# A change to a kernel

A Trainium2 kernel in raw Bass. Each change is traced through the code before it is run; then its result is given, and at the end why.

## The inputs

From the reference program:

~~~python
D_MODEL = 1024
BATCH = 1
SEQ = 256
DEPTH = 1
N_META = 16
D_SSD = D_MODEL
D_CONF = D_MODEL
D_MIX = D_SSD + D_CONF
SSD_HEADDIM = 64
SSD_HEADS = D_SSD // SSD_HEADDIM
SSD_GROUPS = 4
SSD_HPG = SSD_HEADS // SSD_GROUPS
SSD_STATE = 128
SSD_CONV = 4
SSD_CHUNK = 128
D_XBC = D_SSD + 2 * SSD_GROUPS * SSD_STATE
CONF_KERNEL = 31
D_IN = D_SSD + D_XBC + SSD_HEADS + 2 * D_CONF
PEER_HEADS = 8
PEER_NKEYS = 128
PEER_EXPERTS = PEER_NKEYS * PEER_NKEYS
PEER_DKEY = 256
PEER_TOPK = 16
PEER_BLOCK = 256
EPS = 1e-5
DEPTH_2 = 2
CHUNK = 64
Q_BLOCK = 128
N_MIXERS = 3
NEG_INF = -1e30
REL_BUCKETS = 32
REL_MAX_DIST = 128
REL_HEADS = 16
D_FF = 2816
A_HEADS = 8
A_HD = 64
A_VD = 2 * A_HD
B_HEADS = 16
B_Q_RANK = 256
B_KV_RANK = 256
B_VD = 64
IDX_HEADS = 8
IDX_DIM = 64
TOPK_MAX = 256
C_Q_HEADS = 16
C_KV_HEADS = 2
C_GROUP = C_Q_HEADS // C_KV_HEADS
C_HD = 64
WINDOW = 128
WINDOW_CHUNKS = -(-WINDOW // CHUNK)
C_BEHIND = WINDOW_CHUNKS * CHUNK
_drawn_inputs = setup_inputs
def setup_inputs(seed=0):
    out = dict(first_inputs(seed))
    for name, value in second_inputs(seed + 1).items():
        if name != "x":
            out[name + "_2"] = value
    return out
def setup_inputs(seed=0):
    import zlib
    import numpy as np
    out = dict(_drawn_inputs(seed))
    spreads = {}
    factors = {'ssd_D': 2.938, 'conf_ln_b': 2.92, 'b_q_norm_2': 8.0}
    for name, (base, spread) in spreads.items():
        noise = np.random.default_rng([zlib.crc32(name.encode()), seed]).standard_normal(out[name].shape)
        drawn = base * np.exp(spread * noise) if base else spread * noise
        out[name] = __import__('jax').numpy.asarray(drawn.astype(out[name].dtype))
    for name, factor in factors.items():
        out[name] = (out[name] * factor).astype(out[name].dtype)
    return out
~~~

## The kernel

This version passes the check below. Parts that the changes do not touch are left out, as marked.

~~~python
from contextlib import ExitStack
import numpy as np
import concourse.bass as bass
from concourse import mybir
F32 = mybir.dt.float32
F32R = mybir.dt.float32r
BF16 = mybir.dt.bfloat16
U32 = mybir.dt.uint32
ALU = mybir.AluOpType
ACT = mybir.ActivationFunctionType
AX = mybir.AxisListType.X
P = 128
# ... lines 13 to 70 left out
for _name, _n in [("ident", P), ("mean_d", P), ("ones", P), ("mean_256", P), ("mean_64", P),
                  ("mean_128", P), ("upper", P), ("later", P), ("causal", P), ("iota", P), ("iota_8", 16), ("eps", 2)]:
# ... lines 73 to 75 left out
def shape_constants():
# ... lines 77 to 89 left out
    put("iota_8", np.broadcast_to(8 * np.arange(16), (P, 16)))
# ... lines 91 to 103 left out
def build(nc, a, out):
# ... lines 105 to 107 left out
    with ExitStack() as ctx:
# ... lines 109 to 112 left out
        with nc.sbuf_tensor("router", [P, KD * T], F32) as router:
            pass
        with nc.sbuf_tensor("hot_keys_2", [P, 2, 8, P], F32) as hot_b:
            pass
        h = sb("h", [P, KD, T])
        with nc.sbuf_tensor("high_digit", [P, P, 16], F32) as high_digit:
            with nc.sbuf_tensor("diff", [P, 2, 8, P], F32) as diff:
# ... lines 120 to 122 left out
        with nc.sbuf_tensor("hots", [P, KD * T], F32) as hots:
            pass
        with nc.sbuf_tensor("hid_parts", [P, 4, SEQ], F32R) as hid_parts:
            pass
        sq = sb("sq", [P, KD, T])
        rstd = sb("rstd", [P, T])
        std = sb("std", [P, T])
        with nc.sbuf_tensor("ring_lo", [P, RING, SLOT], F32R) as ring_lo:
# ... lines 131 to 140 left out
        def C(name, n=P):
            return con[:, CON[name]:CON[name] + n]
# ... lines 143 to 159 left out
        def bc(v, axis, n):
            shape = list(v.shape)
            shape.insert(axis, n)
            return v.unsqueeze(axis).broadcast_to(shape)
# ... lines 164 to 175 left out
        dve_step = sem("dve_step")
# ... lines 177 to 179 left out
            def link(ins):
                count[0] += 1
                ins.then_inc(step, 1)
                eng.wait_ge(step, count[0])
# ... lines 184 to 195 left out
        slot_t = sb("slot_t", [P, 3, SEQ])
        onehot = slot_t[0:BUCKETS, :, :].rearrange("p a t -> p (a t)")[:, 0:REL]
        rel_w = slot_t[0:BUCKETS, :, :].rearrange("p a t -> p (a t)")[:, REL:REL + HEADS]
        with nc.sbuf_tensor("mixer_part", [P, P * SEQ - REL - 2 * KD * HEADS], F32):
            with nc.sbuf_tensor("w_dt_hi", [P, KD, HEADS], F32R) as w_dt_hi:
                with nc.sbuf_tensor("w_dt_lo", [P, KD, HEADS], F32R) as w_dt_lo:
                    pass
        with nc.sbuf_tensor("before", [P, GATED_AT], F32):
            with nc.sbuf_tensor("gated_hi", [P, FF_CHUNKS, T], F32R) as gated_hi:
                with nc.sbuf_tensor("gated_lo", [P, FF_CHUNKS, T], F32R) as gated_lo:
                    with nc.sbuf_tensor("o_hi", [P, KD, T], F32R) as o_hi:
                        with nc.sbuf_tensor("o_lo", [P, KD, T], F32R) as o_lo:
                            with nc.sbuf_tensor("w_heads_hi", [P, KD, 8], F32R) as w_heads_hi:
                                with nc.sbuf_tensor("w_heads_lo", [P, KD, 8], F32R) as w_heads_lo:
# ... lines 210 to 241 left out
        tap_sums = slot_t[:, 0:2, :].rearrange("p a t -> p (a t)")
        VECTOR_TILES, POOL_TILES = (0, 1, 2, 3, 6, 7), (4, 5)
        POOL_STEPS = CONF_TAPS // 2 + 1
        xdtd = Carve(sq[:, :, :].rearrange("p k t -> p (k t)"), KD * T)(2, D)
# ... lines 246 to 334 left out
        slots_ready = sem("slots_ready")
        hot_dve, hot_act, hot_diff, hot_abs = [
            sem(n) for n in ("hot_dve", "hot_act", "hot_diff", "hot_abs")]
# ... lines 338 to 376 left out
        def column(row, tok):
            if isinstance(tok, int):
                return slot_t[:, row, tok:tok + 1]
            return slot_t[:, row, bass.ds(tok, 1)]
# ... lines 381 to 450 left out
        def _(pe):
# ... lines 452 to 475 left out
            def summed_stats(norm, c0):
                pe.wait_ge(sq_sum, (KD - 1) * (SUMMED[norm] + 1))
                nc.tensor.matmul(ps[:, 4, c0:T], C("mean_d"), sq[:, 0, c0:T], start=True, stop=True).then_inc(stat_ready, 1)
# ... lines 479 to 517 left out
            for k in range(KD // 2):
                pe.wait_ge(sq_pair, k + 1)
                last = nc.tensor.matmul(ps[:, 4, 0:T], C("mean_d"), sq[:, 2 * k, :], start=k == 0, stop=k == KD // 2 - 1)
# ... lines 521 to 544 left out
            def cumulate():
                pe.wait_ge(dt_sums, 4)
                for c, (t0, n) in enumerate(CHUNKS):
                    r = dt_tok[0:n, c, HEADS:2 * HEADS]
                    a0 = c * 3 * HEADS
                    nc.tensor.matmul(ps[0:n, 4, a0:a0 + HEADS], C("upper")[0:n, 0:n], r, start=True, stop=True)
                    nc.tensor.matmul(ps[0:n, 4, a0 + HEADS:a0 + 2 * HEADS], C("later")[0:n, 0:n], r, start=True, stop=True)
                    last = nc.tensor.matmul(ps[:, 4, a0 + 2 * HEADS:a0 + 3 * HEADS], C("ones")[0:n, :], r, start=True, stop=True)
# ... lines 553 to 582 left out
            def decay_rows(i):
# ... lines 584 to 593 left out
                for r in range(4):
                    nc.tensor.matmul(ps[:, 5 + i % 2, r * P:(r + 1) * P],
                                     dta_rows[:, c - 1, (4 * g + r) * P:(4 * g + r + 1) * P], C("upper"),
# ... lines 597 to 642 left out
            def conf_mean(i):
# ... lines 644 to 647 left out
                return nc.tensor.matmul(ps[:, 3, 0:SEQ], C("mean_d"), conf[:, (VECTOR_TILES + POOL_TILES)[i], :],
# ... lines 649 to 653 left out
            for j in range(KD):
                pe.wait_ge(gsq_done, j + 1)
                g = j // 2
                last = nc.tensor.matmul(ps[0:GROUPS, 6, 0:SEQ], group_mean[:, GROUPS - 1 - g:2 * GROUPS - 1 - g], sq[:, j, META:T],
# ... lines 658 to 683 left out
            for k in range(KD):
                pe.wait_ge(csq_done, k + 1)
                last = nc.tensor.matmul(ps[:, 4, 0:SEQ], C("mean_d"), hid_sq(k), start=k == 0, stop=k == KD - 1)
# ... lines 687 to 714 left out
            for n in range(SEQ // 8):
                b = n % 2
                pe.wait_ge(hot_dve, n + 1)
# ... lines 718 to 752 left out
            def ffn1_first(u0, bank_out, hi, lo):
                n = 8 * NORM["ffn1"]
                def final_sums(k):
# ... lines 756 to 758 left out
                    nc.tensor.matmul(ps[:, 5, 0:SEQ], C("mean_d"), sq[:, k, META:T], start=k == 0, stop=k == KD - 1)
                    return nc.tensor.matmul(ps[:, 4, META:T], weight_1[:, k:k + 1].broadcast_to([P, P]), sq[:, k, META:T],
                                            start=k == 0, stop=k == KD - 1)
                pe.wait_ge(h_ready, 2)
                for k in range(KD):
                    nc.tensor.matmul(ps[:, 4, 0:META], C("mean_d"), meta_sq[:, k, :], start=k == 0, stop=k == KD - 1)
# ... lines 765 to 784 left out
            def qk_square_sum(i):
                pe.wait_ge(qk_sq, i + 1)
                nc.tensor.matmul(ps[0:2 * HEADS, 5, 0:T], pair_mean[:, 2 * (HEADS - 1 - i):2 * (HEADS - 1 - i) + 2 * HEADS],
                                 sq[:, i % 8, :], start=i == 0, stop=i == HEADS - 1).then_inc(head_stat, 1)
# ... lines 789 to 859 left out
            def o_square_sum(i):
# ... lines 861 to 863 left out
                last = nc.tensor.matmul(ps[0:KD, 2, 0:T], head_mean[:, KD - 1 - i:2 * KD - 1 - i], sq[:, i, :],
# ... lines 865 to 878 left out
            nc.tensor.matmul(ps[:, 2, 0:2], C("ones")[0:64, :], small[0:64, 0, 0:2], start=True, stop=True).then_inc(lam_mm, 1)
# ... lines 880 to 929 left out
            def lat_sum(i):
# ... lines 931 to 933 left out
                for k in range(2):
                    last = nc.tensor.matmul(ps[:, 4, 0:T], C("mean_256"), sq[:, 2 * i + k, :], start=k == 0, stop=k == 1)
# ... lines 936 to 970 left out
            nc.tensor.matmul(ps[:, 4, 0:T], C("mean_64"), sq[:, 4, :], start=True, stop=True).then_inc(lat_stat, 1)
# ... lines 972 to 985 left out
            def q_square_sum(hd):
# ... lines 987 to 989 left out
                nc.tensor.matmul(ps[0:HEADS, 4, 0:SEQ], q_mean[:, HEADS - 1 - hd:2 * HEADS - 1 - hd], sq[:, 2 * hd % 8, 0:SEQ],
# ... lines 991 to 1072 left out
        def _(dve):
# ... lines 1074 to 1131 left out
            for k in range(KD // 2):
                dve.wait_ge(sq_ready, 2 * k + 2)
                V_.tensor_tensor(sq[:, 2 * k, :], sq[:, 2 * k, :], sq[:, 2 * k + 1, :], ALU.add).then_inc(sq_pair, 1)
# ... lines 1135 to 1171 left out
            link(V_.tensor_scalar(R(6), R(4), 1.0, None, ALU.is_equal))
# ... lines 1173 to 1206 left out
            def copy_dt():
# ... lines 1208 to 1211 left out
                for c in range(2):
                    V_.tensor_copy(dta_rows[:, c, :].rearrange("p (h l) -> p h l", l=P),
                                   bc(dt_tok[:, 1 + c, HEADS:2 * HEADS], 2, P)).then_inc(dta_spread, 1)
# ... lines 1215 to 1219 left out
            def scale_x(c):
                n = CHUNKS[c][1]
                for half in range(2):
                    dve.wait_ge(turned, (3 * c if c < 2 else 6) + half + 1)
                    V_.tensor_tensor(xdt[0:n, c, half * 512:(half + 1) * 512].rearrange("p (h d) -> p h d", d=64),
                                     ps[0:n, 5 + half, :].rearrange("p (h d) -> p h d", d=64),
                                     bc(dt_tok[0:n, c, half * 8:half * 8 + 8], 2, 64), ALU.mult).then_inc(xdt_done, 1)
            def keep_state(c):
                dve.wait_ge(state_mm, c + 1)
                for half in range(2):
# ... lines 1230 to 1232 left out
                    else:
                        link(V_.tensor_tensor(dst.rearrange("p (h d) -> p h d", d=64),
                                              state[:, 0, half * 512:(half + 1) * 512].rearrange("p (h d) -> p h d", d=64),
                                              bc(cum[:, 1, 2 * HEADS + 8 * half:2 * HEADS + 8 * half + 8], 2, 64), ALU.mult))
# ... lines 1237 to 1239 left out
            def decay_in(i):
# ... lines 1241 to 1245 left out
                for r in range(4):
                    ins = V_.scalar_tensor_tensor(dst[:, r, :], ps[:, 5 + i % 2, r * P:(r + 1) * P], cum[:, c, 4 * g + r:4 * g + r + 1],
                                                  C("causal"), ALU.add, ALU.add)
                ins.then_inc(dec_in, 1)
            def decay_out(i):
                dve.wait_ge(dec_done, i + 1)
                dst = dec_l[:, i % 2, :].rearrange("p (r l) -> p r l", l=P)
                V_.tensor_tensor(dst, dst, bc(ps[:, (7, 3)[i % 2], 0:P], 1, 4), ALU.mult).then_inc(m_done, 1)
# ... lines 1254 to 1309 left out
            for e in range(16):
# ... lines 1311 to 1313 left out
                if e < KD:
                    V_.scalar_tensor_tensor(sq[:, e, META:T], h[:, e, META:T], V("norm_ffn", e), rstd[:, META:T],
                                            ALU.mult, ALU.mult).then_inc(xn_raw, 1)
            dve.wait_ge(xn_raw, KD)
            for k in range(KD):
                link(V_.tensor_copy(hw_hi[:, k, META:T], sq[:, k, META:T]))
                V_.tensor_tensor(hw_lo[:, k, META:T], sq[:, k, META:T], hw_hi[:, k, META:T].bitcast(F32),
                                 ALU.subtract).then_inc(xn_ready, 1)
            def top16(values, places, src):
                for r in range(2):
                    v, ix = values[:, 8 * r:8 * r + 8], places[:, 8 * r:8 * r + 8]
                    step(V_.max(v, src))
                    step(V_.max_index(ix, v, src))
                    if r == 0:
                        step(V_.match_replace(src, v, src, TAKEN))
            def lookup(dst, place, table, pick):
                step(V_.tensor_tensor(pick, bc(place, 2, TOPK), bc(C("iota", TOPK), 1, TOPK), ALU.is_equal))
                step(V_.tensor_tensor(pick, pick, bc(table, 1, TOPK), ALU.mult))
                step(V_.tensor_reduce(dst, pick, AX, ALU.add))
            results, ahead = [0], [2]
            def step(ins):
                link(ins)
                results[0] += 1
                if results[0] % 4 == 0 and ahead[0] < RING * SAFE + 2:
                    low("down", ahead[0])
                    ahead[0] += 1
            dve.wait_ge(xn_ready, KD)
            dve.wait_ge(h_spilled, 16)
            link(V_.memset(zeros, 0.0))
            for t in range(2):
                dve.wait_ge(s_done, 4 * t + 4)
                for hd in range(PEER_HEADS):
                    for half in range(2):
                        top16(top_v[:, half, :], top_i[:, half, :], scores[:, t, 2 * hd + half, :])
                    step(V_.tensor_copy(top_f[:, :, :], top_i[:, :, :]))
                    step(V_.tensor_tensor(cand, bc(top_v[:, 0, :], 2, TOPK), bc(top_v[:, 1, :], 1, TOPK), ALU.add))
                    span = slice(hd * TOPK, (hd + 1) * TOPK)
                    top16(gate[:, t, span], top_a[:, 0, :], cand.rearrange("p a b -> p (a b)"))
                    step(V_.tensor_scalar(top_a[:, 1, :], top_a[:, 0, :], 15, None, ALU.bitwise_and))
                    step(V_.tensor_scalar(top_a[:, 0, :], top_a[:, 0, :], 4, None, ALU.logical_shift_right))
                    step(V_.tensor_copy(pos_f[:, :, :], top_a[:, :, :]))
                    lookup(exp_1[:, t, span], pos_f[:, 0, :], top_f[:, 0, :], pick_a)
                    lookup(exp_2[:, t, span], pos_f[:, 1, :], top_f[:, 1, :], pick_b)
            g3 = gate.rearrange("p t (h k) -> p (t h) k", k=TOPK)
            less = cand.rearrange("p a b -> p (a b)")
            g_in = less.rearrange("p (g k) -> p g k", k=TOPK)
            link(V_.tensor_tensor(g_in, g3, g3[:, :, 0:1].broadcast_to([P, TOPK, TOPK]), ALU.subtract))
            V_.tensor_copy(g3, g_in).then_inc(gate_in, 1)
            low_u = less.bitcast(U32).rearrange("p (t s) -> p t s", s=P)
            dve.wait_ge(gate_in, 1)
            link(V_.tensor_copy(low_u, exp_2))
            link(V_.tensor_scalar(low_u, low_u, 7, None, ALU.bitwise_and))
            link(V_.tensor_copy(exp_low, low_u))
            link(V_.tensor_tensor(exp_high, exp_2, exp_low, ALU.subtract))
            assert ahead[0] <= RING * TURN_AT - 2
            while ahead[0] < RING * TURN_AT - 2:
                low("down", ahead[0])
                ahead[0] += 1
            dve.wait_ge(gate_exp, 1)
            sums = gsum.rearrange("p t h -> p (t h)")
            link(V_.tensor_reduce(sums, g3, AX, ALU.add))
            link(V_.reciprocal(sums, sums))
            V_.tensor_tensor(g3, g3, bc(sums, 2, TOPK), ALU.mult).then_inc(gate_in, 1)
            for s in range(4):
                low("down", RING * TURN_AT - 2 + s)
            dve.wait_ge(route_turned, 1)
            flat = slot_t.rearrange("p a t -> p (a t)")
            low_keys = std[:, 0:SEQ]
            V_.tensor_copy(flat[:, 0:512], ps[:, 4, :])
            V_.tensor_copy(flat[:, 512:768], ps[:, 5, 0:256])
            V_.tensor_copy(low_keys, ps[:, 5, 256:512]).then_inc(slots_ready, 1)
            dve.wait_ge(slots_ready, 1)
            gate_low = ps[:, 4:8, :].rearrange("p b (t k) -> p (b t) k", k=8)
            def low_digits(q):
                toks = slice(64 * q, 64 * q + 64)
                v = gate_low[:, toks, :]
                link(V_.tensor_tensor(v, bc(low_keys[:, toks], 2, 8), bc(C("iota", 8), 1, 64), ALU.is_equal))
                link(V_.tensor_tensor(v, v, bc(slot_t[:, 2, toks], 2, 8), ALU.mult))
            for q in range(4):
                low("down", RING * TURN_AT + 2 + q)
                low_digits(q)
            with dve.Fori(TURN_AT + 1, UNITS["down"] // RING) as it:
                for s in range(RING):
                    low("down", s + 2, it)
            def high_digits(q):
                at_tok = 64 * (q % 2)
                link(V_.tensor_tensor(high_digit[:, at_tok:at_tok + 64, :], bc(slot_t[:, 1, 64 * q:64 * q + 64], 2, 16),
                                      bc(C("iota_8", 16), 1, 64), ALU.is_equal))
            def one_hots(n):
                if n >= 2:
                    dve.wait_ge(gates_mm, n - 1)
                at_tok = 8 * (n % 16)
                V_.tensor_tensor(hot_b[:, n % 2, :, :].rearrange("p t (a k) -> p t a k", k=8),
                                 bc(high_digit[:, at_tok:at_tok + 8, :], 3, 8), bc(gate_low[:, 8 * n:8 * n + 8, :], 2, 16),
                                 ALU.mult).then_inc(hot_dve, 1)
            def gate_hidden(n):
                dve.wait_ge(gates_mm, n + 1)
                v = hid[:, :, 8 * n:8 * n + 8]
                b = n % 2
                V_.tensor_tensor(v, v, ps[:, 2 * b:2 * b + 2, :].rearrange("p c (t i) -> p i (c t)", i=P),
                                 ALU.mult).then_inc(gated_hid, 1)
            dve.wait_ge(unit_done, UNIT0["up"])
            high_digits(0)
            one_hots(0)
            one_hots(1)
            high_digits(1)
            for n in range(SEQ // 8):
                gate_hidden(n)
                if n in (8, 16):
                    dve.wait_ge(hot_dve, n)
                    high_digits(n // 8 + 1)
                if n + 2 < SEQ // 8:
                    one_hots(n + 2)
            def hidden_low(it, c):
                dve.wait_ge(hid_hi_done, it * 4 + (c + 1))
                b = c % PARTS
                V_.tensor_tensor(hid_parts[:, 2 + b, :], at(hid, it * 4 + c), hid_parts[:, b, :].bitcast(F32),
                                 ALU.subtract).then_inc(hid_split, 1)
            hidden_low(0, 0)
            hidden_low(0, 1)
            with dve.Fori(0, UNITS["up"] // RING - 1) as it:
                for s in range(RING):
                    low("up", s + 2, it)
                    hidden_low(it, s + 2)
            nf, g1 = (vec[:, VEC[n]:VEC[n] + KD] for n in ("norm_final", "ln_ffn1"))
            dve.wait_ge(meta_loaded, 16)
            link(V_.tensor_tensor(gain_1, nf, g1, ALU.mult))
            link(V_.scalar_tensor_tensor(weight_1, nf, 1 / D, nf, ALU.mult, ALU.mult))
            link(V_.tensor_scalar(weight_1, weight_1, EPS_2 / D, None, ALU.add))
            link(V_.memset(eps_both, EPS_1 * EPS_2))
            h_meta, scaled = h[:, :, 0:META], std[:, 0:P].rearrange("p (k t) -> p k t", t=META)
            link(V_.tensor_tensor(scaled, h_meta, bc(g1, 2, META), ALU.mult))
            link(V_.tensor_copy(hw_hi[:, :, 0:META], scaled))
            link(V_.tensor_tensor(hw_lo[:, :, 0:META], scaled, hw_hi[:, :, 0:META].bitcast(F32), ALU.subtract))
            link(V_.tensor_tensor(meta_sq, h_meta, h_meta, ALU.mult))
            for s in range(UNITS["up"] - RING, UNITS["up"]):
                low("up", s + 2)
                if s + 2 < UNITS["up"]:
                    hidden_low(0, s + 2)
            dve.wait_ge(h_back, 16)
            dve.wait_ge(unit_done, UNIT0["up"] + UNITS["up"])
            for half in range(2):
                V_.tensor_copy(y_tok[:, 1, half * 512:(half + 1) * 512], ps[:, 2 + half, :]).then_inc(y_tok_ready, 1)
            def add_y(j):
                dve.wait_ge(y_acc, j // 2 * 2 + 2)
                V_.tensor_tensor(h[:, j, META:T], ps[:, 4 + j // 2, (j % 2) * SEQ:(j % 2 + 1) * SEQ], h[:, j, META:T],
                                 ALU.add).then_inc(h_ready, 1)
            def first_lo(k):
                dve.wait_ge(hw_high, KD + k + 1)
                V_.scalar_tensor_tensor(hw_lo[:, k, META:T], h[:, k, META:T], gain_1[:, k:k + 1], hw_hi[:, k, META:T].bitcast(F32),
                                        ALU.mult, ALU.subtract).then_inc(hw_ready, 1)
            add_y(0)
            add_y(1)
            for j in range(KD):
                if j + 2 < KD:
                    add_y(j + 2)
                first_lo(j)
            h_rstd = q_a[:, 0, 0:SEQ]
            def final_norm(j):
                if j == 0:
                    dve.wait_ge(h_ready, KD + 1)
                    link(V_.reciprocal(h_rstd, h_rstd))
                V_.scalar_tensor_tensor(h[:, j, META:T], h[:, j, META:T], V("norm_final", j), h_rstd,
                                        ALU.mult, ALU.mult).then_inc(h_ready, 1)
            def ffn(f, c0, base):
                g0 = FF_CHUNKS * (f - 1)
                name = f"ffn{f}_in"
                u0 = UNIT0[name]
                low(name, 2)
                invert(f"ffn{f}", c0)
                def group(it, first):
                    for s in range(RING):
                        p = s // 2
                        dve.wait_ge(unit_done, it * 4 + (u0 + s + 1))
                        V_.tensor_tensor((up_a, up_b)[s % 2][:, p, c0:T], ps[:, s, 0:T - c0], rstd[:, c0:T],
                                         ALU.mult).then_inc(acc_free, 1)
                        if not (first and s == 0):
                            low(name, s + 2, it)
                        if f == 1 and isinstance(it, int) and it:
                            final_norm((it - 1) * RING + s)
                        if s % 2:
                            n = g0 + p + 1
                            dve.wait_ge(acc_free, it * 4 + (OUT0[name] + s + 1))
                            dve.wait_ge(silu_ready, it * 2 + n)
# ... lines 1498 to 1565 left out
            def meta_start():
# ... lines 1567 to 1571 left out
                V_.tensor_tensor(s, s, bc(meta_stat[0:META, 0, :], 2, META), ALU.subtract).then_inc(meta_sums, 1)
            def meta_end():
# ... lines 1574 to 1578 left out
                link(V_.tensor_tensor(s, s, bc(total, 2, META), ALU.mult))
# ... lines 1580 to 1741 left out
        def _(act):
            A_ = nc.scalar.activation
            def squares(norm, c0, signal, first):
                for k in range(KD):
                    act.wait_ge(signal, first + k + 1 if signal is not h_loaded else first)
                    A_(sq[:, k, c0:T], h[:, k, c0:T], ACT.Square).then_inc(sq_ready, 1)
# ... lines 1748 to 1779 left out
            A_(R(2), R(1), ACT.Abs).then_inc(dt_funcs, 1)
            act.wait_ge(dt_funcs, 1)
            A_(R(3), R(2), ACT.Exp, scale=-1.0).then_inc(dt_funcs, 1)
            A_(dt_rows[0:HEADS, 9, 0:1], V("a_log", 0, HEADS), ACT.Exp).then_inc(dt_funcs, 1)
            act.wait_ge(dt_sums, 2)
            A_(R(7), R(4), ACT.Ln).then_inc(dt_funcs, 1)
            high("xbc", 6)
            xbc_silu(0)
            xbc_silu(1)
            xbc_silu(2)
            def conf_sigmoid(j):
                act.wait_ge(unit_done, UNIT0["conf"] + 2 * j + 2)
                if j >= 2:
                    act.wait_ge(glu_done, j - 1)
                A_(sig[:, j % 2, :], ps[:, (2 * j + 1) % 3, 0:T], ACT.Sigmoid).then_inc(sig_ready, 1)
            for e in range(4, 18):
                if e >= 7:
                    high("xbc", e)
                if e >= 7:
                    xbc_silu(e - 4)
                if e == 15:
                    act.wait_ge(cum_mm, 1)
                    A_(cum[0:META, 0, HEADS:2 * HEADS], ps[0:META, 4, HEADS:2 * HEADS], ACT.Exp).then_inc(cum_exp, 1)
                    A_(cum[:, 1, HEADS:3 * HEADS], ps[:, 4, 4 * HEADS:6 * HEADS], ACT.Exp).then_inc(cum_exp, 1)
            xbc_silu(14)
            xbc_silu(15)
            made = [0]
            def tap_product(n):
                for at_step in range(made[0], min(made[0] + n, len(POOL_TILES) * POOL_STEPS)):
                    i, p = at_step // POOL_STEPS, at_step % POOL_STEPS
                    j = POOL_TILES[i]
                    if p == 0:
                        act.wait_ge(glu_done, j + 1)
                        if i == 0:
                            act.wait_ge(pads_clear, 1)
                        else:
                            act.wait_ge(tap_added, POOL_STEPS * i)
                    elif p >= 3:
                        act.wait_ge(tap_added, POOL_STEPS * i + p - 2)
                    for k in range(2 * p, min(2 * p + 2, CONF_TAPS)):
                        dst = (products[:, p % 2, :] if p else tap_sums)[:, (k % 2) * SEQ:(k % 2 + 1) * SEQ]
                        x, w = glu[:, j, META + k:META + k + SEQ], V("conf_w", j * CONF_TAPS + k)
                        if k == 0:
                            ins = A_(dst, x, ACT.Identity, bias=V("conf_b", j), scale=w)
                        else:
                            ins = A_(dst, x, ACT.Copy, scale=w)
                    ins.then_inc(tap_products, 1)
                made[0] += n
            for e in range(16):
                high("conf", e + 2)
                if e % 2:
                    conf_sigmoid(e // 2)
                if e >= 10:
                    tap_product(1)
                if 4 <= e < 6:
                    n = CHUNKS[e - 4][1]
                    act.wait_ge(turned, 3 * (e - 4) + 3)
                    A_(b_tok[0:n, e - 4, :], ps[0:n, 7, :], ACT.Copy).then_inc(btok_done, 1)
            def z_copy(e):
                act.wait_ge(unit_done, UNIT0["z"] + e + 1)
                A_(z[:, e, :], ps[:, (16 + e) % 3, 0:SEQ], ACT.Copy).then_inc(z_raw, 1)
            def row_exp(i):
                act.wait_ge(dec_in, i + 1)
                A_(dec_l[:, i % 2, :], dec_l[:, i % 2, :], ACT.Exp).then_inc(dec_done, 1)
                if i >= 2:
                    act.wait_ge(cs_done, i - 1)
                A_(ecs[:, i % 2, :], ps[:, 5 + i % 2, :], ACT.Exp).then_inc(ecs_done, 1)
            for e in range(8):
                if e < 6:
                    high("z", e + 2)
                row_exp(e)
                z_copy(e)
                tap_product(2)
            act.wait_ge(z_raw, KD)
            def gated_square(j):
                act.wait_ge(gated_y, j + 1)
                A_(sq[:, j, META:T], y[:, j, :], ACT.Square).then_inc(gsq_done, 1)
            for e in range(8):
                A_(z[:, e, :], z[:, e, :], ACT.Silu).then_inc(z_ready, 1)
                if e >= 3:
                    gated_square(e - 3)
            A_(std[:, 0:1], eps[EPS_1], ACT.Sqrt)
            for j in range(5, KD):
                gated_square(j)
            act.wait_ge(gstat, 1)
            A_(gate_std[0:GROUPS, 0, :], ps[0:GROUPS, 6, 0:SEQ], ACT.Sqrt, bias=eps[EPS_1][0:GROUPS]).then_inc(gstd_done, 1)
            tap_product(len(POOL_TILES) * POOL_STEPS - made[0])
            for k in range(KD):
                act.wait_ge(centred, k + 1)
                A_(hid_sq(k), conf[:, k, :], ACT.Square).then_inc(csq_done, 1)
            act.wait_ge(mean_mm, 2)
            A_(std[:, 0:SEQ], ps[:, 4, 0:SEQ], ACT.Sqrt, bias=eps[EPS_1]).then_inc(cstd_done, 1)
            for k in range(KD):
                act.wait_ge(ln_in, k + 1)
                A_(mix[:, KD + k, :], conf[:, k, :], ACT.Silu, bias=V("ln_b", k), scale=V("ln_g", k)).then_inc(mix_ready, 1)
            for k in range(KD):
                act.wait_ge(acc_free, OUT0["mix_out"] + k + 1)
                A_(sq[:, k, META:T], h[:, k, META:T], ACT.Square).then_inc(sq_ready, 1)
                if 5 <= k < 7:
                    high("query", k - 5)
            high("query", 2)
            root("peer", META, EPS_1)
            for e in range(1, 16):
                high("query", e + 2)
            act.wait_ge(u_saved, 16)
            for i in range(8):
                t, b = i // 4, i % 4
                act.wait_ge(s_mm, i + 1)
                A_(scores[:, t, 4 * b:4 * b + 4, :].rearrange("p j k -> p (j k)"), ps[:, 5 + i % 2, :], ACT.Copy).then_inc(s_done, 1)
            def hots_act(n):
                b = n % 2
                rows = hot_a[:, b, :, :].rearrange("p i k -> p (i k)")
                act.wait_ge(hot_diff, n + 1)
                if n >= 2:
                    act.wait_ge(gates_mm, n - 1)
                A_(rows, diff[:, b, :, :].rearrange("p i k -> p (i k)") if n >= 2 else rows, ACT.Abs).then_inc(hot_abs, 1)
                act.wait_ge(hot_abs, n + 1)
                A_(rows, rows, ACT.Relu, bias=C("ones", 1), scale=-1.0).then_inc(hot_act, 1)
            def hidden(first, last):
                with act.Fori(first, last) as it:
                    for s in range(RING):
                        high("down", s + 2, it)
                        act.wait_ge(unit_done, it * RING + (UNIT0["down"] + s + 1))
                        A_(at(hid, it * RING + s), ps[:, s, 0:SEQ], ACT.Gelu).then_inc(acc_free, 1)
            act.wait_ge(s_mm, 8)
            hidden(0, TURN_AT - 1)
            act.wait_ge(gate_in, 1)
            g = gate.rearrange("p t k -> p (t k)")
            A_(g, g, ACT.Exp).then_inc(gate_exp, 1)
            hidden(TURN_AT - 1, P // RING - 1)
            hots_act(0)
            hots_act(1)
            hidden(P // RING - 1, P // RING)
            def hidden_high(it, c):
                if not (isinstance(it, int) and it * 4 + c < PARTS):
                    act.wait_ge(unit_done, it * 4 + (UNIT0["up"] + c - 1))
                A_(hid_parts[:, c % PARTS, :], at(hid, it * 4 + c), ACT.Copy).then_inc(hid_hi_done, 1)
            act.dma_start(bias_rows.rearrange("h (q r) -> h q r", r=REL), bc(u_table, 1, P)).then_inc(u_spread, 16)
            for n in range(2, SEQ // 8):
                hots_act(n)
            act.wait_ge(gated_hid, SEQ // 8)
            hidden_high(0, 0)
            hidden_high(0, 1)
            with act.Fori(0, UNITS["up"] // RING - 1) as it:
                for s in range(RING):
# ... lines 1925 to 1934 left out
            for k in range(KD):
                act.wait_ge(h_ready, k + 1)
                A_(hw_hi[:, k, META:T], h[:, k, META:T], ACT.Copy, scale=gain_1[:, k:k + 1]).then_inc(hw_high, 1)
                A_(sq[:, k, META:T], h[:, k, META:T], ACT.Square).then_inc(sq_ready, 1)
            def ffn(f, c0):
# ... lines 1940 to 1960 left out
                for e in range(UNITS[name]):
                    if f < 4 or e + 2 < UNITS[name]:
                        high(name, e + 2)
                    if e % 3 == 2 and f < 4:
                        j = e // 3
                        act.wait_ge(acc_free, OUT0[name] + j + 1)
                        A_(sq[:, j, 0:T], h[:, j, 0:T], ACT.Square).then_inc(sq_ready, 1)
# ... lines 1968 to 1975 left out
            for e in range(16):
# ... lines 1977 to 1981 left out
                A_(sq[:, e % 8, :], (q_a, k_a)[e // 8][:, e % 8, :], ACT.Square).then_inc(qk_sq, 1)
# ... lines 1983 to 2008 left out
            def copy_o(hd):
                act.wait_ge(o_mm, hd + 1)
                A_(sq[:, hd, META:T], ps[:, 7, 0:SEQ], ACT.Square).then_inc(o_sq, 1)
# ... lines 2012 to 2016 left out
            for hd in range(8):
# ... lines 2018 to 2030 left out
                if hd == 6:
                    act.wait_ge(meta_mm, 3)
                    meta_v = ps[:, 2, 0:KD * META].rearrange("p (h k) -> p h k", k=META)
                    A_(sq[:, :, 0:META], meta_v, ACT.Square)
# ... lines 2035 to 2046 left out
            for j in range(KD):
# ... lines 2048 to 2052 left out
                A_(sq[:, j, 0:T], h[:, j, 0:T], ACT.Square).then_inc(sq_ready, 1)
# ... lines 2054 to 2058 left out
            def lat_square(e):
                act.wait_ge(acc_free, OUT0["b_in"] + e + 1)
                A_(sq[:, e, :], lat[:, e, :] if e < 4 else k_idx[:, 0, :], ACT.Square).then_inc(lat_sq, 1)
# ... lines 2062 to 2084 left out
            def query_part(j, b):
# ... lines 2086 to 2090 left out
                if j:
# ... lines 2092 to 2096 left out
                    A_(sq[:, i % 8, 0:SEQ], x, ACT.Square).then_inc(qa_sq, 1)
# ... lines 2098 to 2136 left out
                A_(pb_0[0:META, hd % 2, :], ps[0:META, 4, 0:SEQ], ACT.Copy).then_inc(b_copied, 1)
                act.wait_ge(b_turned, 2 * hd + 2)
                A_(pb_1[:, hd % 2, :], ps[:, 5, 0:SEQ + P], ACT.Copy).then_inc(b_copied, 1)
            def o_part(pair):
                act.wait_ge(b_o_mm, 2 * pair + 2)
                A_(o_hi[:, pair, 0:SEQ], ps[:, 6 + pair % 2, 0:SEQ], ACT.Copy).then_inc(o_high, 1)
            b_exps(0)
            value_part(4)
            value_part(5)
            for hd in range(HEADS):
                if hd + 1 < HEADS:
                    b_exps(hd + 1)
                b_copy(hd)
                if hd >= 2 and hd % 2 == 0:
                    o_part(hd // 2 - 1)
                if hd in (3, 5, 7, 9):
                    high("b_out", hd // 2 - 1)
            o_part(KD - 1)
            for j in range(KD):
                if j < 4:
                    high("b_out", j + 4)
                elif j < 6:
                    high("ffn4_in", j - 4)
                act.wait_ge(acc_free, OUT0["b_out"] + j + 1)
                A_(sq[:, j, META:T], h[:, j, META:T], ACT.Square).then_inc(sq_ready, 1)
            ffn(4, META)
        @block.gpsimd
        def _(pool):
            nc.gpsimd.memset(glu[:, :, 0:CONF_TAPS - 1], 0.0).then_inc(pads_clear, 1)
            pool.wait_ge(con_loaded, 16)
            nc.gpsimd.tensor_copy(ident_bf[:, :], ident).then_inc(pads_clear, 1)
            nc.gpsimd.memset(group_mean, 0.0).then_inc(pads_clear, 1)
            pool.wait_ge(pads_clear, 3)
            nc.gpsimd.tensor_copy(group_mean[:, GROUPS - 1:GROUPS], C("mean_256", 1)).then_inc(pads_clear, 1)
            for e in range(UNITS["xbc"] + 10):
                part_low(nc.gpsimd, "xbc", 0, e)
            for c in range(2):
                n = CHUNKS[c][1]
                pool.wait_ge(cum_exp, 2)
                pool.wait_ge(xdt_done, 2 * c + 2)
                nc.gpsimd.tensor_tensor(xdtd[0:n, c, :].rearrange("p (h d) -> p h d", d=64),
                                        xdt[0:n, c, :].rearrange("p (h d) -> p h d", d=64),
                                        bc(cum[0:n, c, HEADS:2 * HEADS], 2, 64), ALU.mult).then_inc(xdtd_done, 1)
                part_low(nc.gpsimd, "conf", 0, 10 + c)
            added = [0]
            def tap_add(n):
                for at_step in range(added[0], min(added[0] + n, len(POOL_TILES) * POOL_STEPS)):
                    i, p = at_step // POOL_STEPS, at_step % POOL_STEPS + 1
                    if p > 1:
                        pool.wait_ge(tap_added, POOL_STEPS * i + p - 1)
                    if p < POOL_STEPS:
                        m = 512 if p < POOL_STEPS - 1 else SEQ
                        pool.wait_ge(tap_products, POOL_STEPS * i + p + 1)
                        nc.gpsimd.tensor_tensor(tap_sums[:, 0:m], tap_sums[:, 0:m], products[:, p % 2, 0:m], ALU.add).then_inc(tap_added, 1)
                    else:
                        nc.gpsimd.tensor_tensor(conf[:, POOL_TILES[i], :], tap_sums[:, 0:SEQ], tap_sums[:, SEQ:2 * SEQ],
                                                ALU.add).then_inc(tap_added, 1)
                added[0] += n
            for e in range(12, 18):
                part_low(nc.gpsimd, "conf", 0, e)
                if e >= 14:
                    tap_add(1)
            for i in range(8):
                c, g = 1 + i // 4, i % 4
                t0 = CHUNKS[c][0]
                if 1 <= i < 7:
                    part_low(nc.gpsimd, "z", 0, i + 1)
                pool.wait_ge(ecs_done, i + 1)
                if i >= 2:
                    pool.wait_ge(y_mm, i - 1)
                nc.gpsimd.tensor_tensor(cs_c[:, i % 2, :].rearrange("p (r l) -> p r l", l=P),
                                        ecs[:, i % 2, :].rearrange("p (r l) -> p r l", l=P),
                                        bc(xbc[:, 12 + g, t0:t0 + P], 1, 4), ALU.mult).then_inc(cs_done, 1)
                tap_add(2)
            tap_add(len(POOL_TILES) * POOL_STEPS - added[0])
            def sum_squares(norm, c0):
                at0 = (KD - 1) * SUMMED[norm]
                for k in range(1, KD):
                    pool.wait_ge(sq_ready, 8 * NORM[norm] + k + 1)
                    if k > 1:
                        pool.wait_ge(sq_sum, at0 + k - 1)
                    nc.gpsimd.tensor_tensor(sq[:, 0, c0:T], sq[:, 0, c0:T], sq[:, k, c0:T], ALU.add).then_inc(sq_sum, 1)
            sum_squares("peer", META)
            pool.wait_ge(slots_ready, 1)
            for n in range(SEQ // 8):
                if n == 2:
                    pool.wait_ge(unit_done, UNIT0["up"])
                if n >= 4:
                    pool.wait_ge(hot_abs, n - 1)
                nc.gpsimd.tensor_tensor((diff if n >= 2 else hot_a)[:, n % 2, :, :], bc(C("iota"), 1, 8),
                                        bc(slot_t[:, 0, 8 * n:8 * n + 8], 2, P), ALU.subtract).then_inc(hot_diff, 1)
            pool.wait_ge(sq_ready, 8 * NORM["ffn1"] + KD)
            nc.gpsimd.memset(pair_mean[:, :], 0.0)
            nc.gpsimd.memset(q_mean[:, :], 0.0)
            nc.gpsimd.memset(head_mean[:, :], 0.0).then_inc(means_made, 1)
            pool.wait_ge(means_made, 1)
            for half in range(2):
                at_col = 2 * (HEADS - 1) + half
                nc.gpsimd.tensor_copy(pair_mean[:, at_col:at_col + 1], C("mean_64")[:, 64 * half:64 * half + 1])
            nc.gpsimd.tensor_copy(pair_rows[0:2 * HEADS, :, :], bc(ident[0:2 * HEADS, 0:2 * HEADS], 2, 64))
            nc.gpsimd.tensor_copy(q_mean[:, HEADS - 1:HEADS], C("mean_256", 1))
            nc.gpsimd.tensor_copy(head_mean[:, KD - 1:KD], C("mean_128", 1)).then_inc(means_made, 1)
            pool.wait_ge(mask_loaded, 16)
            pool.wait_ge(bias_loaded, 32)
            for hd in range(HEADS):
                pool.wait_ge(gated_ready, hd + 1)
                nc.gpsimd.tensor_tensor(bias[:, hd, :], bias[:, hd, :], mask[:, 0, :], ALU.add).then_inc(bias_ready, 1)
            for norm in ("a", "ffn2", "ffn3", "b"):
                sum_squares(norm, 0)
            for hd in range(HEADS):
                pool.wait_ge(qa_sq, 2 * hd + 2)
                a, b = 2 * hd % 8, (2 * hd + 1) % 8
                nc.gpsimd.tensor_tensor(sq[:, a, 0:SEQ], sq[:, a, 0:SEQ], sq[:, b, 0:SEQ], ALU.add).then_inc(qa_pair, 1)
            pool.wait_ge(sel_ready, 1)
            for hd in range(HEADS):
                if hd >= 7:
                    pool.wait_ge(b_p_ready, hd - 6)
                nc.gpsimd.tensor_tensor(bias[:, hd, :], bias[:, hd, :], sel[:, 0, :], ALU.add).then_inc(sel_added, 1)
            sum_squares("ffn4", META)
def column_blocks(w):
    k, n = w.shape
    return w.reshape(k // P, P, n // P, P).transpose(2, 1, 0, 3)
def two_units(w):
    k, n = w.shape
    return w.reshape(2, k // P // 2, P, n // P, P).transpose(3, 0, 2, 1, 4).reshape(2 * n // P, P, k // P // 2, P)
def three_units(w):
    k, n = w.shape
    full = np.concatenate([w, np.zeros((3 * D - k, n), w.dtype)])
    return full.reshape(3, KD, P, n // P, P).transpose(3, 0, 2, 1, 4).reshape(3 * n // P, P, KD, P)
def by_partition(v):
    return v.reshape(-1, P).T
def layout(i):
    f = {k: np.asarray(v) for k, v in i.items()}
    a = {}
    tokens = lambda x: x.T.reshape(KD, P, -1).transpose(1, 0, 2)
    a["x"], a["meta"], a["meta_2"] = tokens(f["x"][0]), tokens(f["meta_tokens"]), tokens(f["meta_tokens_2"])
    w = f["w_in"][0]
    cols = column_blocks
    a["z"] = cols(w[:, :D])
    a["xbc"] = cols(w[:, D:3 * D])
    a["w_dt"] = w[:, 3 * D:3 * D + HEADS].reshape(KD, P, HEADS).transpose(1, 0, 2).reshape(P, KD * HEADS)
    c = cols(w[:, 3 * D + HEADS:])
    a["conf"] = np.stack([c[:8], c[8:]], 1).reshape(16, P, KD, P)
    a["mix_out"] = two_units(f["w_out"][0])
    a["query"] = cols(f["peer_w_query"][0])
    keys = np.stack([f["peer_sub_keys_1"][0], f["peer_sub_keys_2"][0]], 1).reshape(16, KEYS, P)
    a["keys"] = keys.transpose(2, 0, 1).reshape(P, 16 * KEYS)
# ... lines 2284 to 2324 left out
~~~

## The check

Each version is built for the chip and then run in the instruction-level simulator with its race detector on. The run must end, and the outputs must be finite and agree with the reference within bounds. A version can fail by a data race, a semaphore race, a deadlock, NaN or inf, wrong values, a read of memory that it has not written, or a refusal by the build. The simulator fills memory that was never written with NaN and refuses most reads of bytes that still belong to an earlier tile.

## Change 1, to the kernel above

~~~diff
--- before.py
+++ after.py
@@ -1384,6 +1384,11 @@
             V_.tensor_copy(low_keys, ps[:, 5, 256:512]).then_inc(slots_ready, 1)
             dve.wait_ge(slots_ready, 1)
             gate_low = ps[:, 4:8, :].rearrange("p b (t k) -> p (b t) k", k=8)
+            early_digit = sq.rearrange("p k c -> p (k c)")[:, 0:2 * P * 8].rearrange("p (t a) -> p t a", a=16)
+            def high_digits(q, table):
+                at_tok = 64 * (q % 2)
+                link(V_.tensor_tensor(table[:, at_tok:at_tok + 64, :], bc(slot_t[:, 1, 64 * q:64 * q + 64], 2, 16),
+                                      bc(C("iota_8", 16), 1, 64), ALU.is_equal))
             def low_digits(q):
                 toks = slice(64 * q, 64 * q + 64)
                 v = gate_low[:, toks, :]
@@ -1392,19 +1397,17 @@
             for q in range(4):
                 low("down", RING * TURN_AT + 2 + q)
                 low_digits(q)
+                if q >= 2:
+                    high_digits(q - 2, early_digit)
             with dve.Fori(TURN_AT + 1, UNITS["down"] // RING) as it:
                 for s in range(RING):
                     low("down", s + 2, it)
-            def high_digits(q):
-                at_tok = 64 * (q % 2)
-                link(V_.tensor_tensor(high_digit[:, at_tok:at_tok + 64, :], bc(slot_t[:, 1, 64 * q:64 * q + 64], 2, 16),
-                                      bc(C("iota_8", 16), 1, 64), ALU.is_equal))
             def one_hots(n):
                 if n >= 2:
                     dve.wait_ge(gates_mm, n - 1)
                 at_tok = 8 * (n % 16)
                 V_.tensor_tensor(hot_b[:, n % 2, :, :].rearrange("p t (a k) -> p t a k", k=8),
-                                 bc(high_digit[:, at_tok:at_tok + 8, :], 3, 8), bc(gate_low[:, 8 * n:8 * n + 8, :], 2, 16),
+                                 bc((early_digit if n < 16 else high_digit)[:, at_tok:at_tok + 8, :], 3, 8), bc(gate_low[:, 8 * n:8 * n + 8, :], 2, 16),
                                  ALU.mult).then_inc(hot_dve, 1)
             def gate_hidden(n):
                 dve.wait_ge(gates_mm, n + 1)
@@ -1413,15 +1416,13 @@
                 V_.tensor_tensor(v, v, ps[:, 2 * b:2 * b + 2, :].rearrange("p c (t i) -> p i (c t)", i=P),
                                  ALU.mult).then_inc(gated_hid, 1)
             dve.wait_ge(unit_done, UNIT0["up"])
-            high_digits(0)
             one_hots(0)
             one_hots(1)
-            high_digits(1)
+            high_digits(2, high_digit)
             for n in range(SEQ // 8):
                 gate_hidden(n)
-                if n in (8, 16):
-                    dve.wait_ge(hot_dve, n)
-                    high_digits(n // 8 + 1)
+                if n == 8:
+                    high_digits(3, high_digit)
                 if n + 2 < SEQ // 8:
                     one_hots(n + 2)
             def hidden_low(it, c):
~~~

### Trace

1. The diff, in order.
 - Hunk 1 adds `early_digit`, a view of `sq` over flat elements 0:2048, read as 128 tokens by 16. It also moves `high_digits` up and gives it a `table` argument.
 - Hunk 2 calls `high_digits(0, early_digit)` and `high_digits(1, early_digit)` after `low_digits(2)` and `low_digits(3)`, before the `down` Fori. The old definition goes.
 - `one_hots` now picks `early_digit` for n < 16 and `high_digit` otherwise.
 - Hunk 3 removes the calls for quarters 0 and 1 after the `unit_done` wait. It puts `high_digits(2, high_digit)` after `one_hots(1)` and `high_digits(3, high_digit)` at n == 8. `dve.wait_ge(hot_dve, n)` goes at n = 8 and 16.

2. Shapes. `sq = sb("sq", [P, KD, T])` has 8 * 272 = 2176 floats per partition, so 0:2048 is in bounds. Quarters 0 and 1 write tokens 0..63 and 64..127, since `at_tok = 64 * (q % 2)`. The operands are SBUF tensors on VectorE, float32, in the form the old call used, so each is legal. `C("iota_8", 16)` and `slot_t[:, 1, ...]` are loaded before, the latter under `dve.wait_ge(slots_ready, 1)`.

3. Table indices. For n = 0, `at_tok` is 0 in `early_digit`; for n = 15 it is 120; for n = 16 it is 0 in `high_digit`, filled from quarter 2; for n = 24 it is 64, from quarter 3. `one_hots(24)` is issued in the trip n = 22, long after quarter 3 was made at n = 8. `one_hots(16)` is issued at n = 14, after quarter 2. Each table write is in `link`, which waits on `dve_step`, so the reads on the same engine follow completed writes.

4. Do the dropped `hot_dve` waits matter? Formerly quarter 2 overwrote tokens that earlier `one_hots` had read. Now `high_digit` gets quarters 2 and 3 once each, in halves that nothing has read. Nothing remains for those waits to protect.

5. Are older uses of `sq` finished? `hw_lo[:, k, META:T]` reads `sq[:, k, META:T]` with `.then_inc(xn_ready, 1)`, and VectorE waits `dve.wait_ge(xn_ready, KD)` before the top-16 work. PE's read of `sq[:, 0, ...]` and Pool's `sum_squares("peer", META)` come before the statistic behind the `rstd` used to write that same `sq`. Under the name `sq`, the bytes are free at `low_digits(2)`.

6. Which other names cover those bytes? The scopes use `with ...: pass` as overlays: a tensor allocated and released leaves its range to what follows. Before `sq` stand these lines: `with nc.sbuf_tensor("hots", [P, KD * T], F32) as hots: pass`, then `hid_parts` in the same form, then `sq = sb("sq", [P, KD, T])`. No persistent allocation lies between them, so `hots`, `hid_parts` and `sq` start at one address. `hots` is 2176 floats, exactly the extent of `sq`.

7. Is `high_digit` at that address as well? It follows `h` and is released with `diff`; lines 120 to 122 then come before `hots`, and whether they allocate something persistent is not shown. If they do not, `high_digits(2, high_digit)` would overwrite early tokens 0..63 before `one_hots(2)`. The passing code separates the cases: Pool waits `unit_done, UNIT0["up"]` before writing `diff`, and VectorE did so before writing `high_digit`. That fits an overlay on operands of the `down` matmuls, such as `hw_hi` and `hw_lo`, rather than on `sq`. This collision is therefore less likely, though not excluded.

8. What lives in `hots` during the new lifetime? Its carving is in left-out lines. `hot_b` and `diff` have their own printed allocations, each `[P, 2, 8, P]`, 2048 floats. `hot_a`, indexed `hot_a[:, b, :, :]` with the same shape, has no printed allocation, and 2048 floats fit in the 2176 of `hots`. Pool writes it for n = 0 and 1 with no `unit_done` wait, so its bytes must be free during `down`, as those of `sq` are. The name, size and timing agree on `hot_a` being carved from `hots`.

9. Order of the two writers on that reading. Pool waits `pool.wait_ge(slots_ready, 1)` and writes `hot_a[:, 0]` and `hot_a[:, 1]`: floats 0..1023 and 1024..2047. VectorE signals `slots_ready`, runs `low_digits(0)` to `(2)`, then writes `early_digit` floats 0..1023, and after `low_digits(3)` floats 1024..2047. No wait on `hot_diff`, `hot_abs` or `hot_act` stands before these writes. ACT later rewrites the same rows with `ACT.Abs` and `ACT.Relu`, after `hot_diff`. The Trainium skill states that engines run in parallel and synchronise only through semaphores.

10. Did the old code share these bytes? It wrote only `high_digit`, behind `unit_done`. The early table is the first use of `sq` between `slots_ready` and `gated_hid`. The later overlay `hid_parts` is written after `act.wait_ge(gated_hid, SEQ // 8)`. By then every `one_hots` has run, so that overlay closes.

11. Deadlock and semaphores. No increment is removed, `link` counts itself, and the removed waits release nothing. The added VectorE work before the Fori waits on no other engine, so no cycle or ambiguous wait appears.

12. Weighing. Indices, table lifetimes and old readers of `sq` close. The open place is the overlay `hots` on `sq`: Pool on `hot_a` against VectorE on `early_digit`, with only a shared starting signal. The carving line is not printed, which leaves some doubt. The conflict would be reported as a race before any wrong output is compared, so a data race is the forecast.

Verdict before the run: it fails with a data race (chance of passing: 17 in 100).

### Result

The version failed with a data race.

~~~text
RaceCondition: Single-core race (core 0)
WRITE(sq) without proper synchronization with prior op WRITE(hots) which is Pool instruction #99, but this WRITE is only synchronized with Pool instructions through #98.
Prior Instruction I-14734 :  PL TensorTensor wait:S[slots_ready]>=1 out=[dt.float32@hots_set:[[2176, 128], [1, 1024]]] in=[dt.float32@con_set+1152:[[1298, 128], [0, 8], [1, 128]], dt.float32@slot_t_set:[[768, 128], [1, 8], [0, 128]]] op=AluOpType.subtract  update:S[hot_diff]++1
Current Instruction I-10410 : DVE TensorTensor wait:S[dve_step]>=701 out=[dt.float32@sq_set:[[2176, 128], [1, 1024]]] in=[dt.float32@slot_t_set+256:[[768, 128], [1, 64], [0, 16]], dt.float32@con_set+1280:[[1298, 128], [0, 64], [1, 16]]] op=AluOpType.is_equal  update:S[dve_step]++1
~~~

## Why change 1 failed

Another version passed the same check. Against the failing version (the hunks that bear on the fault; 2 others are left out):

~~~diff
--- before.py
+++ after.py
@@ -1384,11 +1384,6 @@
             V_.tensor_copy(low_keys, ps[:, 5, 256:512]).then_inc(slots_ready, 1)
             dve.wait_ge(slots_ready, 1)
             gate_low = ps[:, 4:8, :].rearrange("p b (t k) -> p (b t) k", k=8)
-            early_digit = sq.rearrange("p k c -> p (k c)")[:, 0:2 * P * 8].rearrange("p (t a) -> p t a", a=16)
-            def high_digits(q, table):
-                at_tok = 64 * (q % 2)
-                link(V_.tensor_tensor(table[:, at_tok:at_tok + 64, :], bc(slot_t[:, 1, 64 * q:64 * q + 64], 2, 16),
-                                      bc(C("iota_8", 16), 1, 64), ALU.is_equal))
             def low_digits(q):
                 toks = slice(64 * q, 64 * q + 64)
                 v = gate_low[:, toks, :]
@@ -1397,17 +1392,19 @@
             for q in range(4):
                 low("down", RING * TURN_AT + 2 + q)
                 low_digits(q)
-                if q >= 2:
-                    high_digits(q - 2, early_digit)
             with dve.Fori(TURN_AT + 1, UNITS["down"] // RING) as it:
                 for s in range(RING):
                     low("down", s + 2, it)
+            def high_digits(q):
+                at_tok = 64 * (q % 2)
+                link(V_.tensor_tensor(high_digit[:, at_tok:at_tok + 64, :], bc(slot_t[:, 1, 64 * q:64 * q + 64], 2, 16),
+                                      bc(C("iota_8", 16), 1, 64), ALU.is_equal))
             def one_hots(n):
                 if n >= 2:
                     dve.wait_ge(gates_mm, n - 1)
                 at_tok = 8 * (n % 16)
                 V_.tensor_tensor(hot_b[:, n % 2, :, :].rearrange("p t (a k) -> p t a k", k=8),
-                                 bc((early_digit if n < 16 else high_digit)[:, at_tok:at_tok + 8, :], 3, 8), bc(gate_low[:, 8 * n:8 * n + 8, :], 2, 16),
+                                 bc(high_digit[:, at_tok:at_tok + 8, :], 3, 8), bc(gate_low[:, 8 * n:8 * n + 8, :], 2, 16),
                                  ALU.mult).then_inc(hot_dve, 1)
             def gate_hidden(n):
                 dve.wait_ge(gates_mm, n + 1)
@@ -1416,13 +1413,15 @@
                 V_.tensor_tensor(v, v, ps[:, 2 * b:2 * b + 2, :].rearrange("p c (t i) -> p i (c t)", i=P),
                                  ALU.mult).then_inc(gated_hid, 1)
             dve.wait_ge(unit_done, UNIT0["up"])
+            high_digits(0)
             one_hots(0)
             one_hots(1)
-            high_digits(2, high_digit)
+            high_digits(1)
             for n in range(SEQ // 8):
                 gate_hidden(n)
-                if n == 8:
-                    high_digits(3, high_digit)
+                if n in (8, 16):
+                    dve.wait_ge(hot_dve, n)
+                    high_digits(n // 8 + 1)
                 if n + 2 < SEQ // 8:
                     one_hots(n + 2)
             def hidden_low(it, c):
~~~

`hots` is allocated and released just before `sq = sb("sq", [P, KD, T])`, so both names cover the same 2176 floats. The change made `early_digit` from `sq` floats 0:2048. VectorE signals `slots_ready`; Pool then runs its first subtract, into `hot_a`, which the message shows as `hots_set` elements 0 to 1023. VectorE, after `low_digits(2)`, writes `high_digits(0, early_digit)` to `sq_set` elements 0 to 1023. Its only wait is on its own `dve_step`; no printed VectorE line before it waits on `hot_diff`, so Pool #99 is unordered with it, as the message says: "only synchronized with Pool instructions through #98".

The deciding rule comes from the message (two writes to the same bytes need an ordering) and from the code's overlay. The repair's three printed hunks take `early_digit` away and put quarters 0 and 1 back in `high_digit`, after `dve.wait_ge(unit_done, UNIT0["up"])`. They cure the fault rather than silence it. A chip would be harmed too: the Trainium skill's architecture page says engines run in parallel and meet only through semaphores, and `early_digit` and `hot_a` hold different live data, so whichever write lands last destroys the other table. The wrong result itself is not run.

The trace in hindsight. Step 9 decided it, with steps 6 and 8 supplying the overlay. The message settles the doubt of step 8: Pool's subtract does write `hots_set`, 1024 floats from element 0. That `hot_a` was carved from `hots` rested on left-out lines and was inferred from size, name and timing; it held. Step 10's claim that the old code made no use of `sq` there fits the printed lines. The doubt of step 7, whether `high_digit` reaches `sq`, rests on left-out lines and stays open; the report does not name that pair.

To carry over. When a change parks a new table in a tensor whose own uses are over, list every scoped allocation released before that tensor that reaches its bytes, and check that each engine reading or writing those overlaid bytes is ordered with the new write, and that the bytes do not have to hold different live data at the same time.
